# Full-width row broadcast with its row buffer rehomed, a shorter layer-norm square sum, and retimed tensor-engine steps and low-part splits in the mixer

A Trainium2 kernel in raw Bass, reviewed for correctness before it was run.

## The reference

~~~python
import math
import jax, jax.numpy as jnp
from jax import lax
import numpy as np
D_MODEL = 2048
BATCH = 1
SEQ = 256
DEPTH = 1
DEC_BATCH = 8
DEC_SEQ = 4
PAST_LEN = 2048
PAGE_SIZE = 128
D_MIX = D_MODEL
D_MLSTM = D_MIX // 2
N_HEADS = 4
HEAD_DIM = D_MLSTM // N_HEADS
D_CONV = D_MIX - D_MLSTM
CONV_WIDTH = 31
D_FF = 5632
CHUNK = 64
EPS = 1e-6
FFN_RES = 0.5
D_IN = 4 * D_MLSTM + 2 * D_CONV + 2 * N_HEADS
kernel_name = "hymba_mlstm_conformerconv_macaron_step"
def rmsnorm(x, g):
    xf = x.astype(jnp.float32)
    y = xf * lax.rsqrt(jnp.mean(xf * xf, axis=-1, keepdims=True) + EPS)
    return (y * g.astype(jnp.float32)).astype(x.dtype)
def layernorm(x, g, b):
    xf = x.astype(jnp.float32)
    mu = jnp.mean(xf, axis=-1, keepdims=True)
    var = jnp.mean(jnp.square(xf - mu), axis=-1, keepdims=True)
    y = (xf - mu) * lax.rsqrt(var + EPS)
    return (y * g.astype(jnp.float32) + b.astype(jnp.float32)).astype(x.dtype)
def swiglu(x, w_gate, w_up, w_down):
    return (jax.nn.silu(x @ w_gate) * (x @ w_up)) @ w_down
def mlstm_chunkwise(q, k, v, ig, lf, C0, n0, m0):
    B, T, H, Dh = q.shape
    L = math.gcd(T, CHUNK)
    nc = T // L
    def to_chunks(a):
        return jnp.moveaxis(a.reshape((B, nc, L) + a.shape[2:]), 1, 0)
    mask = jnp.tril(jnp.ones((L, L), dtype=bool))
    def step(carry, inp):
        C, n, m = carry
        qc, kc, vc, igc, lfc = inp
        bt = jnp.cumsum(lfc, axis=1).transpose(0, 2, 1)
        it = igc.transpose(0, 2, 1)
        D = bt[..., :, None] - bt[..., None, :] + it[..., None, :]
        D = jnp.where(mask, D, -jnp.inf)
        inter = bt + m[..., None]
        m_t = jnp.maximum(inter, jnp.max(D, axis=-1))
        w_intra = jnp.exp(D - m_t[..., None])
        w_inter = jnp.exp(inter - m_t)
        s = jnp.einsum('blhd,bshd->bhls', qc, kc) * w_intra
        num = (jnp.einsum('bhls,bshd->blhd', s, vc)
               + jnp.einsum('blhd,bhde->blhe', qc, C) * w_inter.transpose(0, 2, 1)[..., None])
        den = jnp.sum(s, axis=-1) + jnp.einsum('blhd,bhd->bhl', qc, n) * w_inter
        denom = jnp.maximum(jnp.abs(den), jnp.exp(-m_t))
        h = num / denom.transpose(0, 2, 1)[..., None]
        m_new = m_t[..., -1]
        g_state = jnp.exp(bt[..., -1] + m - m_new)
        g_keys = jnp.exp(bt[..., -1:] - bt + it - m_new[..., None])
        C_new = g_state[..., None, None] * C + jnp.einsum('bhs,bshd,bshe->bhde', g_keys, kc, vc)
        n_new = g_state[..., None] * n + jnp.einsum('bhs,bshd->bhd', g_keys, kc)
        return (C_new, n_new, m_new), h
    xs = (to_chunks(q), to_chunks(k), to_chunks(v), to_chunks(ig), to_chunks(lf))
    (C, n, m), hs = lax.scan(step, (C0, n0, m0), xs)
    h = jnp.moveaxis(hs, 0, 1).reshape(B, T, H, Dh)
    return h, C, n, m
def conformer_conv(a, b, conv_state, w_dw, b_dw, g_ln, b_ln):
    u = a * jax.nn.sigmoid(b)
    up = jnp.concatenate([conv_state.astype(u.dtype), u], axis=1)
    y = lax.conv_general_dilated(up, w_dw[:, None, :].astype(u.dtype), window_strides=(1,),
                                 padding='VALID', dimension_numbers=('NWC', 'WIO', 'NWC'),
                                 feature_group_count=D_CONV) + b_dw
    y = jax.nn.silu(layernorm(y, g_ln, b_ln))
    return y, up[:, -(CONV_WIDTH - 1):, :]
def layer(x, C0, n0, m0, conv0, p):
    B, T, _ = x.shape
    x = x + FFN_RES * rmsnorm(swiglu(rmsnorm(x, p['g_ffn1_pre']), p['w_ffn1_gate'], p['w_ffn1_up'],
                                     p['w_ffn1_down']), p['g_ffn1_post'])
    h = rmsnorm(x, p['g_mix_pre'])
    proj = h @ p['w_in']
    sizes = [D_MLSTM] * 4 + [D_CONV] * 2 + [N_HEADS] * 2
    cuts = np.cumsum(sizes)[:-1].tolist()
    q, k, v, o, ga, gb, ig, fg = jnp.split(proj, cuts, axis=-1)
    f32 = jnp.float32
    qh = q.astype(f32).reshape(B, T, N_HEADS, HEAD_DIM)
    kh = k.astype(f32).reshape(B, T, N_HEADS, HEAD_DIM) * (HEAD_DIM ** -0.5)
    vh = v.astype(f32).reshape(B, T, N_HEADS, HEAD_DIM)
    i_pre = ig.astype(f32) + p['b_igate'].astype(f32)
    log_f = jax.nn.log_sigmoid(fg.astype(f32) + p['b_fgate'].astype(f32))
    hm, C, n, m = mlstm_chunkwise(qh, kh, vh, i_pre, log_f, C0.astype(f32), n0.astype(f32), m0.astype(f32))
    hm = (jax.nn.sigmoid(o.astype(f32)) * hm.reshape(B, T, D_MLSTM)).astype(x.dtype)
    hc, conv_new = conformer_conv(ga, gb, conv0, p['w_dw'], p['b_dw'], p['g_conv_ln'], p['b_conv_ln'])
    mix = jnp.concatenate([hm, hc.astype(x.dtype)], axis=-1) @ p['w_out']
    x = x + rmsnorm(mix, p['g_mix_post'])
    x = x + FFN_RES * rmsnorm(swiglu(rmsnorm(x, p['g_ffn2_pre']), p['w_ffn2_gate'], p['w_ffn2_up'],
                                     p['w_ffn2_down']), p['g_ffn2_post'])
    return x, C, n, m, conv_new
def setup_inputs(seed: int = 0) -> dict:
    key = jax.random.key(seed)
    ks = iter(jax.random.split(key, 40))
    nrm = lambda shape, s: jax.random.normal(next(ks), shape, jnp.float32) * s
    gain = lambda shape: 1.0 + nrm(shape, 0.05)
    Lr = DEPTH
    b_f = jnp.broadcast_to(jnp.linspace(3.0, 6.0, N_HEADS, dtype=jnp.float32), (Lr, N_HEADS)) + nrm((Lr, N_HEADS), 0.01)
    return {
        "x_prompt": nrm((BATCH, SEQ, D_MODEL), 1.0),
        "x_sample": nrm((DEC_BATCH, DEC_SEQ, D_MODEL), 1.0),
        "state_mlstm_C": nrm((Lr, DEC_BATCH, N_HEADS, HEAD_DIM, HEAD_DIM), 0.1),
        "state_mlstm_n": nrm((Lr, DEC_BATCH, N_HEADS, HEAD_DIM), 0.1),
        "state_mlstm_m": nrm((Lr, DEC_BATCH, N_HEADS), 1.0),
        "state_conv": nrm((Lr, DEC_BATCH, CONV_WIDTH - 1, D_CONV), 0.5),
        "g_ffn1_pre": gain((Lr, D_MODEL)),
        "w_ffn1_gate": nrm((Lr, D_MODEL, D_FF), D_MODEL ** -0.5),
        "w_ffn1_up": nrm((Lr, D_MODEL, D_FF), D_MODEL ** -0.5),
        "w_ffn1_down": nrm((Lr, D_FF, D_MODEL), D_FF ** -0.5),
        "g_ffn1_post": gain((Lr, D_MODEL)),
        "g_mix_pre": gain((Lr, D_MODEL)),
        "w_in": nrm((Lr, D_MODEL, D_IN), D_MODEL ** -0.5),
        "b_igate": nrm((Lr, N_HEADS), 0.1),
        "b_fgate": b_f,
        "w_dw": nrm((Lr, CONV_WIDTH, D_CONV), CONV_WIDTH ** -0.5),
        "b_dw": nrm((Lr, D_CONV), 0.02),
        "g_conv_ln": gain((Lr, D_CONV)),
        "b_conv_ln": nrm((Lr, D_CONV), 0.02),
        "w_out": nrm((Lr, D_MIX, D_MODEL), D_MIX ** -0.5),
        "g_mix_post": gain((Lr, D_MODEL)),
        "g_ffn2_pre": gain((Lr, D_MODEL)),
        "w_ffn2_gate": nrm((Lr, D_MODEL, D_FF), D_MODEL ** -0.5),
        "w_ffn2_up": nrm((Lr, D_MODEL, D_FF), D_MODEL ** -0.5),
        "w_ffn2_down": nrm((Lr, D_FF, D_MODEL), D_FF ** -0.5),
        "g_ffn2_post": gain((Lr, D_MODEL)),
    }
def reference(x_prompt, x_sample, state_mlstm_C, state_mlstm_n, state_mlstm_m, state_conv,
              g_ffn1_pre, w_ffn1_gate, w_ffn1_up, w_ffn1_down, g_ffn1_post,
              g_mix_pre, w_in, b_igate, b_fgate, w_dw, b_dw, g_conv_ln, b_conv_ln, w_out, g_mix_post,
              g_ffn2_pre, w_ffn2_gate, w_ffn2_up, w_ffn2_down, g_ffn2_post):
    sdt = state_mlstm_C.dtype
    Bp = x_prompt.shape[0]
    xp, xs = x_prompt, x_sample
    Cp_l, np_l, mp_l, cp_l = [], [], [], []
    Cs_l, ns_l, ms_l, cs_l = [], [], [], []
    for l in range(DEPTH):
        p = {
            'g_ffn1_pre': g_ffn1_pre[l], 'w_ffn1_gate': w_ffn1_gate[l], 'w_ffn1_up': w_ffn1_up[l],
            'w_ffn1_down': w_ffn1_down[l], 'g_ffn1_post': g_ffn1_post[l],
            'g_mix_pre': g_mix_pre[l], 'w_in': w_in[l], 'b_igate': b_igate[l], 'b_fgate': b_fgate[l],
            'w_dw': w_dw[l], 'b_dw': b_dw[l], 'g_conv_ln': g_conv_ln[l], 'b_conv_ln': b_conv_ln[l],
            'w_out': w_out[l], 'g_mix_post': g_mix_post[l],
            'g_ffn2_pre': g_ffn2_pre[l], 'w_ffn2_gate': w_ffn2_gate[l], 'w_ffn2_up': w_ffn2_up[l],
            'w_ffn2_down': w_ffn2_down[l], 'g_ffn2_post': g_ffn2_post[l],
        }
        C0 = jnp.zeros((Bp, N_HEADS, HEAD_DIM, HEAD_DIM), jnp.float32)
        n0 = jnp.zeros((Bp, N_HEADS, HEAD_DIM), jnp.float32)
        m0 = jnp.zeros((Bp, N_HEADS), jnp.float32)
        conv0 = jnp.zeros((Bp, CONV_WIDTH - 1, D_CONV), xp.dtype)
        xp, Cp, npp, mp, cp = layer(xp, C0, n0, m0, conv0, p)
        xs, Cs, ns, ms, cs = layer(xs, state_mlstm_C[l], state_mlstm_n[l], state_mlstm_m[l], state_conv[l], p)
        Cp_l.append(Cp.astype(sdt)); np_l.append(npp.astype(sdt)); mp_l.append(mp.astype(sdt)); cp_l.append(cp.astype(sdt))
        Cs_l.append(Cs.astype(sdt)); ns_l.append(ns.astype(sdt)); ms_l.append(ms.astype(sdt)); cs_l.append(cs.astype(sdt))
    return (xp, xs,
            jnp.stack(Cp_l), jnp.stack(np_l), jnp.stack(mp_l), jnp.stack(cp_l),
            jnp.stack(Cs_l), jnp.stack(ns_l), jnp.stack(ms_l), jnp.stack(cs_l))
_drawn_inputs = setup_inputs
def setup_inputs(seed=0):
    import zlib
    import numpy as np
    out = dict(_drawn_inputs(seed))
    spreads = {}
    factors = {'b_dw': 3.473, 'b_conv_ln': 7.614, 'g_ffn2_post': 3.455}
    for name, (base, spread) in spreads.items():
        noise = np.random.default_rng([zlib.crc32(name.encode()), seed]).standard_normal(out[name].shape)
        drawn = base * np.exp(spread * noise) if base else spread * noise
        out[name] = __import__('jax').numpy.asarray(drawn.astype(out[name].dtype))
    for name, factor in factors.items():
        out[name] = (out[name] * factor).astype(out[name].dtype)
    return out
~~~

## The kernel before

This version passed the check below.

Parts that the change does not touch are left out, as marked.

~~~python
from contextlib import ExitStack
import concourse.bass as bass
import concourse.mybir as mybir
import numpy as np
F32 = mybir.dt.float32
F32R = mybir.dt.float32r
ALU = mybir.AluOpType
ACT = mybir.ActivationFunctionType
AX_X = mybir.AxisListType.X
P = 128
D_MODEL = 2048
D_FF = 5632
SEQ = 256
NB, NT = 8, 4
NS = NB * NT
TOK = SEQ + NS
H, DH = 4, 256
DC = DH // P
D_MLSTM = H * DH
D_CONV = D_MODEL - D_MLSTM
TAPS = 31
HIST = TAPS - 1
EPS = 1e-6
XC = D_MODEL // P
CC = D_CONV // P
CH = 8
SLOTS = 4
PIECE = CH * P
FF_HALVES = (24, 20)
HEAD_TILES = 12
LOOK = 3
SQ_BUFS = 2
START_SPLITS = {2: 3, 3: 4, 4: 6, 5: 7, 6: 9, 7: 10, 8: 12, 9: 14}
X_GROUPS = ((0, 1), (1, 2), (2, 4), (4, 6), (6, 8), (8, 12), (12, 16))
NEXT_SPLITS = {4: 5, 5: 8, 6: 10, 7: 12, 8: 14, 9: 15}
NEXT_LOW = {4: 7, 5: 9, 6: 11, 7: 13, 8: 15, 9: 16, 10: 16, 11: 16}
LAST_GROUPS = ((0, 2), (2, 6), (6, 9), (9, 11))
LAST_POOL = ((11, 13), (13, 15), (15, 16))
LAST_BANK = 5
BLOCKS = (0, P, TOK - P)
FIRST = 5
UP_PIECES = [2 * n * XC // CH for n in FF_HALVES]
DOWN_PIECES = [XC * n // CH for n in FF_HALVES]
FFN_PIECES = sum(UP_PIECES) + sum(DOWN_PIECES)
FFN_TILES = sum(2 * n + XC for n in FF_HALVES)
GATE_P, GATE_T = FFN_PIECES, FFN_TILES
HEAD_P, HEAD_T = GATE_P + XC // CH, GATE_T + 1
OUT_P, OUT_T = HEAD_P + H * HEAD_TILES * XC // CH, HEAD_T + H * HEAD_TILES
FFN2_P, FFN2_T = OUT_P + XC * XC // CH, OUT_T + XC
PIECES = FFN2_P + FFN_PIECES
GAINS = ("g_ffn1_pre", "g_ffn1_post", "g_mix_pre", "g_mix_post", "g_ffn2_pre", "g_ffn2_post")
V_TAP = len(GAINS) * XC
V_BDW = V_TAP + CC * TAPS
V_GLN = V_BDW + CC
V_BLN = V_GLN + CC
VEC = V_BLN + CC
R_BM, R_EM, R_GK, R_WI, ROWS = 0, TOK, 2 * TOK, 3 * TOK, 3 * TOK + NS
HI_AT, LO_AT = 64, 96
PADT = 1 + SEQ + NB * (1 + NT)
UP_W = HIST + SEQ + NB * (HIST + NT)
DEC_AT = HIST + SEQ
DEC_W = HIST + NT
NEW_C = UP_W - SEQ
MIX = H * HEAD_TILES * XC // CH
CONV_AT = (0, 20, 44, 68)
KEYS_AT = (8, 32, 56, 80)
GATE_O_AT = (28, 52, 76, 92)
TAP_PAIRS = (4, 3, 3, 4)
TAPS_FROM = (13, 10, 10, 10)
LATE = (3, 0, 0, 3)
MIX_FROM = (FIRST - 1) * XC // CH
DVE_LO = {h + k for h in KEYS_AT[1:3] for k in (12, 13, 14, 20, 21)} | {h + k for h in KEYS_AT[:1] for k in (18, 20, 23)} | {87, 99}
Q_GROUP = 4
def tile_kinds():
    kinds = [None] * (H * HEAD_TILES)
    for h in range(H):
        for n, kind in enumerate(("a0", "b0", "a1", "b1")):
            kinds[CONV_AT[h] // 2 + n] = (h, kind)
        for n, kind in enumerate(("k0", "k1", "v0", "v1", "q0", "q1")):
            kinds[KEYS_AT[h] // 2 + n] = (h, kind)
        for n, kind in enumerate(("o0", "o1")):
            kinds[GATE_O_AT[h] // 2 + n] = (h, kind)
    return kinds
TILE_KINDS = tile_kinds()
def tile_of(h, kind):
    return HEAD_T + TILE_KINDS.index((h, kind))
SPARE_BANK = {4: 5, 5: 6, 6: 7, 7: 4, GATE_T: 5, tile_of(0, "k0"): 6, tile_of(0, "k1"): 7,
# ... lines 88 to 100 left out
class Chain:
    def __init__(self, eng, sem):
        self.eng, self.sem, self.base, self.k, self.i, self.per = eng, sem, 0, 0, None, 0
    def link(self, ins):
        ins.then_inc(self.sem, 1)
        self.k += 1
# ... lines 107 to 112 left out
def hybrid_layer_kernel(nc, stream, x_in, vecs, gate_vec, c_in, n_in, conv_in,
                        y_out, cp_out, np_out, cs_out, ns_out, m_out, conv_out):
    with ExitStack() as ctx:
        def sb(name, shape, dt=F32):
            return ctx.enter_context(nc.sbuf_tensor(name, shape, dt))
        def sem(name):
            return ctx.enter_context(nc.semaphore(name))
# ... lines 120 to 153 left out
        mh = place("mh", [P, D_MLSTM // P, TOK], F32R)
        ml = place("ml", [P, D_MLSTM // P, TOK], F32R)
        qkvo = place("qkvo", [P, 4, DC, TOK])
        yc = place("yc", [P, CC, TOK])
        c_at = arena[0]
        C = place("C", [P, NB, DC, DH])
        lfb = place("lfb", [H, PADT], F32, c_at)
        lfm = place("lfm", [H, PADT], F32, c_at + pad_bytes)
        igp = place("igp", [H, PADT], F32, c_at + 2 * pad_bytes)
        one = place("one", [H, PADT], F32, c_at + 3 * pad_bytes)
        mrun = place("mrun", [H, PADT], F32, c_at + 4 * pad_bytes)
        cpr = place("cpr", [P, DC, DH])
        rows_at = arena[0]
        rows = place("rows", [H, ROWS])
        rows2 = place("rows2", [P, ROWS], F32R, rows_at)
        bc = place("bc", [P, ROWS])
        vtok = place("vtok", [P, 2, DH])
        ktg = place("ktg", [P, 2, DH])
        k4 = place("k4", [P, DH], F32R)
        v4 = place("v4", [P, DH], F32R)
        vs = place("vs", [P, DH])
        wt = place("wt", [P, SEQ + P + NS])
        st = place("st", [P, SEQ + P + NS])
        col = place("col", [P, 6, H])
        qw = place("qw", [P, DC, 2, NS])
        assert arena[0] <= y_end, (arena, y_end)
        arena[0] = y_end
        gt = place("gt", [H, 5, TOK], F32, arena[0])
        rows_hi = place("rows_hi", [H, ROWS], F32R, arena[0])
        vm = place("vm", [P, NB, DH], F32R)
        upad_at = arena[0]
        upad = place("upad", [P, 2, UP_W])
        prod_at = arena[0]
        prod = place("prod", [P, NT, NB, TAPS])
        lnb = place("lnb", [P, 7, TOK], F32, upad_at)
        assert upad_at + 4 * 7 * TOK <= arena[0]
        mask4 = place("mask4", [P, 4, NB], F32, prod_at)
        n0 = place("n0", [P, H, DC, NB])
        nns = place("nns", [P, H, DC, NB])
        nnp = place("nnp", [P, H, DC])
        nred = place("nred", [P, DC, NB])
        ntmp = place("ntmp", [P, DC, NB])
# ... lines 196 to 206 left out
        psum = ctx.enter_context(nc.psum_tensor("bank", [P, 8, 512], F32))
# ... lines 208 to 219 left out
        sq_ready, ssq_added, ssq_clear = sem("sq_ready"), sem("ssq_added"), sem("ssq_clear")
        xsq_ready, xsq_sum, t_ready = sem("xsq_ready"), sem("xsq_sum"), sem("t_ready")
        norm_sum, norm_sd = sem("norm_sum"), sem("norm_sd")
        norm_fac, norm_row, rstd_ready, rpost_ready = (sem("norm_fac"), sem("norm_row"), sem("rstd_ready"),
                                                       sem("rpost_ready"))
        y_scaled, y_new, y_pool, pool_t = sem("y_scaled"), sem("y_new"), sem("y_pool"), sem("pool_t")
        sig_ready, gated, h_f32, h_hi, h_ready = (sem("sig_ready"), sem("gated"), sem("h_f32"),
                                                  sem("h_hi"), sem("h_ready"))
        dve_chain, pool_chain = sem("dve_chain"), sem("pool_chain")
        pads_ready, gf_ready, az_ready, e_ready, ln_ready = (sem("pads_ready"), sem("gf_ready"), sem("az_ready"),
                                                             sem("e_ready"), sem("ln_ready"))
        args_ready, rows_ready, m_ready = sem("args_ready"), sem("rows_ready"), sem("m_ready")
        rows_split_hi, rows_split_lo = sem("rows_split_hi"), sem("rows_split_lo")
        rowsT_done, colT_done, bc_ready, col_ready = (sem("rowsT_done"), sem("colT_done"), sem("bc_ready"),
                                                      sem("col_ready"))
        hist_landed, sigb_ready, u_ready = sem("hist_landed"), sem("sigb_ready"), sem("u_ready")
        tap_chain, red_ready, prod_ready = sem("tap_chain"), sem("red_ready"), sem("prod_ready")
        conv_done, ysum_added = sem("conv_done"), sem("ysum_added")
        w_exp, w_ready, wz_ready, mask_ready = sem("w_exp"), sem("w_ready"), sem("wz_ready"), sem("mask_ready")
        tr_done, dec_hi, dec_lo, vm_ready, tr_evicted = (sem("tr_done"), sem("dec_hi"), sem("dec_lo"),
                                                         sem("vm_ready"), sem("tr_evicted"))
        kv4_ready = sem("kv4_ready")
        qw_ready, den_ready = sem("qw_ready"), sem("den_ready")
        qc_done, qc_evicted, cu_done, cu_evicted = (sem("qc_done"), sem("qc_evicted"), sem("cu_done"),
                                                    sem("cu_evicted"))
# ... lines 245 to 317 left out
        def _(pe):
# ... lines 319 to 378 left out
            def feature_sums():
                pe.matmul(bank[4][:, 0:TOK], ones[:, :], y[:, 0, :], start=True, stop=True).then_inc(norm_sum, 1)
            def token_sums(src, first, last):
                for c, lo in enumerate(BLOCKS):
                    mm = pe.matmul(bank[4][:, c:c + 1], src[:, lo:lo + P], ones[:, 0:1],
                                   start=first and c == 0, stop=last, skip_group_check=True)
                if last:
                    mm.then_inc(norm_sum, 1)
            def post_norm(stage, banks):
                pe.wait_ge(ssq_added, SQ_BUFS + (XC - 1) * (stage + 1))
# ... lines 389 to 393 left out
                for b in banks:
                    for c, (lo, n) in enumerate(((0, P), (P, P), (2 * P, NS))):
                        mm = pe.matmul(bank[b][:, lo:lo + n], nfac[:, c:c + 1].broadcast_to([P, P]),
                                       ident[:, P - n:P], start=True, stop=True)
                    mm.then_inc(norm_row, 1)
            def down(T, g, tiles, n_chunks, tper, gper, i, h_from, half):
                for f in range(tiles * n_chunks):
# ... lines 401 to 440 left out
            post_norm(0, (4,))
            keep_warm(6)
            project_first(GATE_T, GATE_P, XC)
            def broadcast_rows(h):
                if h == 0:
                    pe.wait_ge(args_ready, 1)
                    pe.wait_ge(rows_ready, 5)
                    pe.wait_ge(tile_evicted, tile_of(0, "k1") + 1)
                else:
                    pe.wait_ge(hm_ready, 2 * h)
                    pe.wait_ge(cu_evicted, (NB + 1) * h)
                half = ROWS // 2
                own = pick[HI_AT:LO_AT + H, h:h + 1].broadcast_to([LO_AT + H - HI_AT, P])
                both = rows2[HI_AT:LO_AT + H, :]
                pe.wait_ge(rows_split_hi, 2)
                pe.wait_ge(rows_split_lo, 1)
                pe.matmul(bank[5][:, 0:half], own, both[:, 0:half], start=True, stop=True).then_inc(rowsT_done, 1)
                pe.matmul(bank[6][:, 0:half], own, both[:, half:ROWS], start=True, stop=True).then_inc(rowsT_done, 1)
                if h == 0:
                    I4 = ident[0:H, 0:H]
                    for t in range(2):
                        pe.matmul(bank[7][:, 4 * t:4 * t + 4], rowc[:, t * P:(t + 1) * P], I4, start=True, stop=True)
                        pe.matmul(bank[7][:, 8 + 4 * t:12 + 4 * t], rows[:, R_GK + t * P:R_GK + (t + 1) * P], I4,
                                  start=True, stop=True)
                    for j in range(P // NS):
                        pe.matmul(bank[7][NS * j:NS * (j + 1), 16:20], rowc[:, SEQ:TOK], I4,
                                  start=True, stop=True, tile_position=(0, NS * j))
                        mm = pe.matmul(bank[7][NS * j:NS * (j + 1), 20:24], rows[:, R_GK + SEQ:R_GK + TOK], I4,
                                       start=True, stop=True, tile_position=(0, NS * j))
                    mm.then_inc(colT_done, 1)
            def to_token_major(h):
                pe.wait_ge(kv4_ready, h + 1)
# ... lines 473 to 475 left out
                for j, src in enumerate((2, 1)):
                    for c in range(DC):
                        mm = pe.transpose(bank[7][:, (2 * j + c) * P:(2 * j + c + 1) * P],
                                          kv4[:, src - 1, c, :], ident[:, :])
                mm.then_inc(tr_done, 1)
                pe.wait_ge(bc_ready, 2 * h + 2)
                for b, src in ((5, 2), (6, 1)):
                    for t in range(2):
                        for c in range(DC):
                            mm = pe.transpose(bank[b][:, (2 * t + c) * P:(2 * t + c + 1) * P],
                                              qkvo[:, src, c, t * P:(t + 1) * P], ident[:, :])
                    mm.then_inc(tr_done, 1)
            def scores(h):
                pe.wait_ge(tile_evicted, tile_of(h, "q1") + 1)
                pe.wait_ge(dec_lo, h + 1)
                k, q = qkvo[:, 1, :, :], qkvo[:, 0, :, :]
                for lo, n, s, m, l in ((0, SEQ, 0, P, 0), (SEQ, P, P, P, P), (SEQ + P, NS, SEQ, NS, SEQ)):
                    for c in range(DC):
                        mm = pe.matmul(bank[7][0:m, lo:lo + n], k[:, c, s:s + m], q[:, c, l:l + n], start=(c == 0),
                                       stop=(c == DC - 1))
                mm.then_inc(sc_done, 1)
            def query_memory(h):
                pe.wait_ge(c_landed, 16 * (h + 1))
                pe.wait_ge(qw_ready, h + 1)
                pe.wait_ge(conv_done, 2 * h + 2)
                if h == H - 1:
                    pe.wait_ge(ln_t, CC)
                for r in range(NB // Q_GROUP):
                    for c in range(DC):
                        for j in range(Q_GROUP):
                            mm = pe.matmul(bank[4][NS * j:NS * (j + 1), 0:DH], qw[:, c, r, :],
                                           C[:, r * Q_GROUP + j, c, :], start=(r + c == 0),
                                           stop=(r == NB // Q_GROUP - 1 and c == DC - 1), skip_group_check=True,
                                           tile_position=(0, NS * j))
                mm.then_inc(qc_done, 1)
            def denominators(h):
                pe.wait_ge(st_ready, h + 1)
# ... lines 513 to 535 left out
            def update_memory(h, b):
# ... lines 537 to 543 left out
                for c in range(DC):
                    if b < NB:
                        mm = pe.matmul(out[:, c * DH:(c + 1) * DH], k4[:, c * P:(c + 1) * P], vm[:, b, :],
                                       start=True, stop=True)
                    else:
                        for t in range(2):
                            mm = pe.matmul(out[:, c * DH:(c + 1) * DH], ktg[:, t, c * P:(c + 1) * P],
                                           vtok[:, t, :], start=(t == 0), stop=(t == 1))
                mm.then_inc(cu_done, 1)
            def ln_mean():
                pe.wait_ge(ysum_added, 2 * H)
                pe.matmul(bank[4][:, 0:TOK], ones[:, :], ysum[:, :], start=True, stop=True).then_inc(ln_sum, 1)
            def ln_squares():
                pe.wait_ge(ln_pair, 2)
                for c in range(CC // 2):
                    mm = pe.matmul(bank[4][:, 0:TOK], ones[:, :], lnb[:, c, :], start=(c == 0), stop=(c == CC // 2 - 1))
                mm.then_inc(ln_sqsum, 1)
            updates = {(16, 1): 0, (16, 4): 1, (16, 7): 2, (17, 2): 3, (17, 5): 4, (18, 0): 5, (18, 3): 6, (18, 6): 7,
                       (19, 1): 8}
            def between(p, j):
                for h in range(H):
                    k = p - KEYS_AT[h]
                    late = LATE[h] > 0
                    if (k, j) == (6, 2):
                        broadcast_rows(h)
                    if (k, j) == (9, 2):
                        to_token_major(h)
                    if (k, j) == (13, 1):
                        scores(h)
                    if (k, j) == ((16, 1) if late else (14, 1)):
                        query_memory(h)
                    if (k, j) == (14, 5):
                        denominators(h)
                    if (k, j) == ((17, 5) if late else (15, 5)):
                        attend(h)
                    b = updates.get((k - LATE[h], j))
                    if b is not None:
                        update_memory(h, b)
                if (p, j) == (MIX_FROM, CH - 1):
                    pe.wait_ge(xsq_sum, 2)
                    feature_sums()
                if (p, j) == (89, 0):
                    ln_mean()
                if (p, j) == (92, 2):
                    ln_squares()
            for p in range(MIX_FROM, MIX):
                T, g = HEAD_T + p // 2, HEAD_P + p
                if p % 2 == 0:
                    tile_start(T, 0, None)
                piece_start(g, 0, None)
                for j in range(CH):
                    k = p % 2 * CH + j
                    last = multiply(T, g, j, k, xh, xl, k == 0, k == XC - 1)
                    if j == CH - 1:
# ... lines 598 to 657 left out
        def _(act):
            def split_hi(g, per=0, i=None):
# ... lines 660 to 662 left out
                if g >= SLOTS or i is not None:
                    act.wait_ge(piece_done, at(g - 3, per, i))
                act.activation(whi[:, g % SLOTS, :], raw[:, g % SLOTS, :], ACT.Copy).then_inc(hi_ready, 1)
            def load_table(k, func):
                act.activation(warm[:, k:k + 1], ones[:, 0:1], func)
# ... lines 668 to 675 left out
            def x_operands(g, pre, n_new, splits):
                for c in range(XC):
# ... lines 678 to 680 left out
                    act.wait_ge(x_new, n_new + c + 1)
                    act.activation(xh[:, c, :], x[:, c, :], ACT.Copy, scale=gain(pre, c)).then_inc(x_hi, 1)
                    act.activation(y[:, c, :], x[:, c, :], ACT.Square).then_inc(xsq_ready, 1)
            def first_operands():
# ... lines 685 to 690 left out
                def high(c):
                    group = [a <= c < b for a, b in X_GROUPS].index(True)
                    act.wait_ge(x_landed[group], 16)
                    act.activation(xh[:, c, :], x[:, c, :], ACT.Copy, scale=gain("g_ffn1_pre", c)).then_inc(x_hi, 1)
                def square(c):
                    act.activation(y[:, c, :], x[:, c, :], ACT.Square).then_inc(xsq_ready, 1)
                act.wait_ge(first_landed, 16)
                act.activation(whi[:, 0, 0:FIRST * P], raw[:, 0, 0:FIRST * P], ACT.Copy).then_inc(first_hi, 1)
                act.wait_ge(gain_landed, 16)
                high(0)
                high(1)
                act.wait_ge(landed[0], 16)
                act.activation(whi[:, 0, FIRST * P:PIECE], raw[:, 0, FIRST * P:PIECE], ACT.Copy).then_inc(hi_ready, 1)
                split_hi(1)
                for c in range(2, XC):
# ... lines 706 to 713 left out
            def ffn(g, T, f_from, sq_from, norm_at):
                for half, n in enumerate(FF_HALVES):
                    def gate_up(i, T, f, k, before, after):
# ... lines 717 to 724 left out
                        act.wait_ge(h_f32, at(f + 1, 2, i))
                        act.activation(hh[:, k, :], scr[:, 4, :], ACT.Copy).then_inc(h_hi, 1)
                    if half == 0:
                        load_table(norm_at, ACT.Sqrt)
# ... lines 729 to 752 left out
            def down_body(g, T, tiles, n, per, i, half, sq_from, d0, norm_at):
                t = 0
                for p in range(per):
                    split_hi(g + p + LOOK, per, i)
                    if (p + 1) * CH >= (t + 1) * n:
                        if half == 1:
# ... lines 759 to 772 left out
                            elif c == XC - 1:
                                act.activation(y[:, c, :], src, ACT.Copy).then_inc(tile_evicted, 1)
                        t += 1
            first_operands()
# ... lines 777 to 783 left out
            def gate_logs():
                act.wait_ge(gf_ready, 1)
                act.activation(g_az, g_f, ACT.Abs).then_inc(az_ready, 1)
                act.wait_ge(az_ready, 1)
                act.activation(g_e, g_az, ACT.Exp, scale=-1.0).then_inc(e_ready, 1)
                act.wait_ge(e_ready, 1)
                act.activation(bank[4][0:H, 0:TOK], g_e, ACT.Ln, bias=ones[0:H, 0:1]).then_inc(ln_ready, 1)
            def gate_rows():
                act.wait_ge(args_ready, 1)
# ... lines 793 to 795 left out
                act.activation(rows[:, R_GK:R_GK + SEQ], rowc[:, 0:SEQ], ACT.Exp, bias=rows[:, SEQ - 1:SEQ])\
                   .then_inc(rows_ready, 1)
                act.activation(rows[:, R_GK + SEQ:R_GK + TOK], g_arg[:, 0:NS], ACT.Exp).then_inc(rows_ready, 1)
                act.activation(rows[:, R_WI:ROWS], g_wi[:, 0:NS], ACT.Exp).then_inc(rows_ready, 1)
                act.wait_ge(rows_ready, 5)
                act.activation(rows_hi[:, :], rows[:, :], ACT.Copy).then_inc(rows_split_hi, 1)
                act.activation(rows2[HI_AT:HI_AT + H, :], rows[:, :], ACT.Copy).then_inc(rows_split_hi, 1)
            def conv_part(h, c):
                if h == 0 and c == 9:
# ... lines 805 to 818 left out
            def head_part(h, k):
# ... lines 820 to 822 left out
                if k == 7:
# ... lines 824 to 827 left out
                    for n in range(2):
                        act.wait_ge(rowsT_done, 2 * h + n + 1)
                        act.activation(bc[:, n * half:(n + 1) * half], bank[5 + n][:, 0:half], ACT.Copy)\
                           .then_inc(bc_ready, 1)
# ... lines 832 to 850 left out
                if k == 10:
# ... lines 852 to 855 left out
                    act.activation(v4[:, :], bank[7][:, 0:DH], ACT.Copy, scale=col[:, 5, h:h + 1])
                    act.activation(k4[:, :], bank[7][:, DH:2 * DH], ACT.Copy).then_inc(dec_hi, 1)
                if k == 11:
                    act.wait_ge(tr_done, 3 * h + 3)
# ... lines 860 to 875 left out
                if k == (16 if LATE[h] else 15):
                    act.wait_ge(qc_done, h + 1)
                    if h:
                        act.wait_ge(mix_ready, 2 * h)
                    act.activation(qct[:, :], bank[4][:, 0:DH], ACT.Copy).then_inc(qc_evicted, 1)
                if k == 20 + LATE[h]:
                    act.wait_ge(cu_evicted, (NB + 1) * (h + 1))
                    act.dma_start(cs_out[h], C[:, :, :, :]).then_inc(cs_stored, 16)
                    act.dma_start(cp_out[h], cpr[:, :, :]).then_inc(cp_stored, 16)
            def gate_part(h, o):
# ... lines 886 to 891 left out
                if o in ((7, 7) if h == H - 1 else (5, 7)):
                    for e in (0, 1) if h == H - 1 else ((o - 5) // 2,):
                        act.wait_ge(hm_ready, 2 * h + e + 1)
                        act.activation(mh[:, h * DC + e, :], hm[:, e, :], ACT.Copy).then_inc(hm_hi, 1)
            def ln_part(p):
                if p == 90:
                    act.wait_ge(conv_stored, 16 * H)
                    act.wait_ge(u_ready, 2 * H)
                    act.wait_ge(ln_cent, 1)
                    act.activation(lnb[:, 0:4, :], yc[:, 0:4, :], ACT.Square).then_inc(ln_sq, 1)
                    act.wait_ge(ln_cent, 2)
                    act.activation(lnb[:, 4:7, :], yc[:, 4:7, :], ACT.Square).then_inc(ln_sq, 1)
                    act.activation(scr[:, 0, :], yc[:, 7, :], ACT.Square).then_inc(ln_sq, 1)
                if p == 93:
# ... lines 906 to 912 left out
                           .then_inc(ln_sig, 1)
                if p in (97, 98):
                    n = p - 97
                    act.wait_ge(piece_done, OUT_P)
                    act.wait_ge(ln_silu, 4 * (n + 1))
                    act.activation(xh[:, 4 * n:4 * n + 4, :], yc[:, 4 * n:4 * n + 4, :], ACT.Copy).then_inc(ln_hi, 1)
            for p in range(MIX_FROM, MIX + 8):
                split_hi(HEAD_P + p + LOOK)
                if p == MIX_FROM:
                    load_table(2, ACT.Sqrt)
                    pre_root(2)
                    load_table(7, ACT.Exp)
                    wide = ones[HI_AT:LO_AT + H, 0:1].broadcast_to([LO_AT + H - HI_AT, ROWS])
                    act.activation(rows2[HI_AT:LO_AT + H, :], wide, ACT.Copy, scale=0.0)
                if p == 9:
                    gate_logs()
                if p == 12:
                    gate_rows()
                    act.wait_ge(m_ready, 1)
                    act.dma_start(C[:, :, :, :], c_in[0]).then_inc(c_landed, 16)
                    act.dma_start(m_out[:, 0:NT], mout[:, 0:NT]).then_inc(m_stored, 16)
                    act.dma_start(m_out[:, NT:1 + NB], mout[:, NT:1 + NB]).then_inc(m_stored, 16)
                ln_part(p)
                for h in range(H):
                    conv_part(h, p - CONV_AT[h])
                    head_part(h, p - KEYS_AT[h])
# ... lines 939 to 960 left out
            act.activation(sq[:, 1, :], last, ACT.Square).then_inc(sq_ready, 1)
            act.activation(y[:, XC - 1, :], last, ACT.Copy).then_inc(tile_evicted, 1)
            post_root(3, 1.0)
            split_hi(FFN2_P + 3)
# ... lines 965 to 969 left out
            act.wait_ge(norm_row, 4)
            act.activation(rpost[:, :], bank[5][:, 0:TOK], ACT.Copy).then_inc(rpost_ready, 1)
        @block.vector
        def _(dve):
# ... lines 974 to 1011 left out
            def residual(g, stage, T, post, pre, n_x, n_new):
                dve.wait_ge(norm_row, stage + 1)
                for c in range(XC + 1):
                    if c < XC:
# ... lines 1016 to 1025 left out
                        dve.wait_ge(t_ready, n_new + c + 1)
                        dve.tensor_tensor(x[:, c, :], t, x[:, c, :], ALU.add).then_inc(x_new, 1)
                    if c:
                        x_lo(pre, c - 1, n_x)
# ... lines 1030 to 1032 left out
            def last_residual():
                dve.wait_ge(norm_row, 3)
                dve.wait_ge(y_scaled, LAST_GROUPS[-1][1])
                for n, (a, b) in enumerate(LAST_GROUPS):
# ... lines 1037 to 1040 left out
                    link(dve.tensor_tensor(t, y[:, a:b, :], row, ALU.mult))
                    dve.tensor_tensor(x[:, a:b, :], t, x[:, a:b, :], ALU.add).then_inc(y_new, 1)
            def square_tree(k):
                dve.wait_ge(xsq_ready, k)
# ... lines 1045 to 1116 left out
            def evict(p):
                h, kind = TILE_KINDS[p // 2 - 1]
                T = HEAD_T + p // 2 - 1
# ... lines 1120 to 1142 left out
            first_operands()
            square_tree(XC)
            ffn(0, 0, 0, 0)
            post_factor(1)
            residual(GATE_P, 0, GATE_T, "g_ffn1_post", "g_mix_pre", XC, 0)
            square_tree(2 * XC)
            m0 = gv[:, 2:2 + NB].rearrange("h (b t) -> h b t", t=1)
            dve.wait_ge(small_landed, 32)
            dve.wait_ge(pads_ready, 2)
            dve.tensor_copy(resets(igp), m0)
            dve.tensor_reduce(mask[:, :], mask4[:, :, :].rearrange("p j b -> p b j"), AX_X, ALU.add)\
               .then_inc(mask_ready, 1)
            own = slice(HI_AT, LO_AT + H)
            dve.tensor_tensor(pick[own, :], ident[own, HI_AT:HI_AT + H], ident[own, LO_AT:LO_AT + H], ALU.add)
            pre_factor(2)
            dve.wait_ge(rstd_ready, 2)
            dve.wait_ge(piece_done, HEAD_P + MIX_FROM)
            gates, raw_f, raw_i = bank[tile_bank(GATE_T)], bank[4][0:H, 0:TOK], bank[tile_bank(GATE_T)][0:H, 0:TOK]
            log_f, b_run = bank[4][0:H, 0:TOK], bank[tile_bank(GATE_T)][0:H, 0:PADT]
            bm_dec = bank[4][0:H, 0:NS].rearrange("h (b t) -> h b t", b=NB)
            link(dve.tensor_tensor(raw_f, gates[32:32 + H, 0:TOK], rstd[32:32 + H, :], ALU.mult))
            dve.tensor_scalar(g_f, raw_f, gv[:, 1:2], None, ALU.add).then_inc(gf_ready, 1)
            dve.tensor_tensor(raw_i, raw_i, rstd[0:H, :], ALU.mult).then_inc(tile_evicted, 1)
            dve.wait_ge(tile_evicted, GATE_T + 1)
            for k in range(2):
                dve.tensor_scalar(padded(igp, k), compact(raw_i, k), gv[:, 0:1], None, ALU.add)
# ... lines 1169 to 1184 left out
            dve.tensor_tensor(g_wi[:, 0:NS].rearrange("h (b t) -> h b t", b=NB), bm_dec,
                              m0.broadcast_to([H, NB, NT]), ALU.add).then_inc(args_ready, 1)
            dve.tensor_copy(mout[:, 0:1], mrun[:, SEQ:SEQ + 1])
            dve.tensor_copy(mout[:, 1:1 + NB].rearrange("h (b t) -> h b t", t=1),
# ... lines 1189 to 1202 left out
            def conv_decode(h):
                for j in range(2):
# ... lines 1205 to 1211 left out
                    y_dec = yc[:, n, SEQ:TOK].rearrange("p (b t) -> p t b", t=NT)
                    dve.tensor_reduce(y_dec, prod[:, :, :, :], AX_X, ALU.add).then_inc(red_ready, 1)
                for j in range(2):
                    n = 2 * h + j
# ... lines 1216 to 1232 left out
            def head_part(h, k):
                late = LATE[h] > 0
                if k == 4 and h == 0:
                    dve.wait_ge(rows_split_hi, 1)
                    dve.wait_ge(wz_ready, 1)
                    dve.tensor_tensor(rows2[LO_AT:LO_AT + H, :], rows[:, :], rows_hi[:, :].bitcast(F32), ALU.subtract)\
                       .then_inc(rows_split_lo, 1)
                if k == 7 and h == 0:
                    dve.wait_ge(colT_done, 1)
# ... lines 1242 to 1253 left out
                if k == 12:
# ... lines 1255 to 1268 left out
                    link(last)
                    dve.tensor_tensor(qwn[:, 0, :], qwn[:, 0, :], qwn[:, 1, :], ALU.add).then_inc(qw_ready, 1)
                if k == 13:
                    dve.wait_ge(sc_done, h + 1)
# ... lines 1273 to 1286 left out
                for b in ((0, 1, 2), (3, 4), (5, 6, 7), (8,))[first] if 0 <= first < 4 else ():
                    dve.wait_ge(cu_done, (NB + 1) * h + b + 1)
                    src = bank[4 if b % 2 else 7][:, :]
                    if b < NB:
                        Cb = C[:, b, :, :].rearrange("p c e -> p (c e)")
                        g_st = bc[:, R_WI + b * NT + NT - 1:R_WI + (b + 1) * NT]
                        dve.scalar_tensor_tensor(out=Cb, in0=Cb, scalar=g_st, in1=src, op0=ALU.mult,
                                                 op1=ALU.add).then_inc(cu_evicted, 1)
                    else:
                        if h:
# ... lines 1297 to 1300 left out
            def new_normaliser(h):
# ... lines 1302 to 1306 left out
                link(dve.tensor_reduce(nred[:, :, :].rearrange("p c b -> p (c b)"),
                                       scr[:, 5:7, SEQ:TOK].rearrange("p c (b t) -> p c b t", b=NB), AX_X, ALU.add))
                dve.tensor_tensor(nns[:, h, :, :], ntmp[:, :, :], nred[:, :, :], ALU.add).then_inc(nn_ready, 1)
            def gate_part(h, o):
                late = h == H - 1
# ... lines 1312 to 1321 left out
                                          ALU.subtract).then_inc(mix_ready, 1)
            def ln_part(p):
                mean = bank[4][:, 0:TOK]
                if p == 89:
                    dve.wait_ge(ln_sum, 1)
                    for n in range(2):
                        dve.scalar_tensor_tensor(out=yc[:, 4 * n:4 * n + 4, :],
                                                 in0=mean.unsqueeze(1).broadcast_to([P, 4, TOK]), scalar=-1.0 / D_CONV,
                                                 in1=yc[:, 4 * n:4 * n + 4, :], op0=ALU.mult, op1=ALU.add)\
                           .then_inc(ln_cent, 1)
                if p == 91:
                    dve.wait_ge(ln_sq, 3)
                    dve.tensor_tensor(lnb[:, 0:3, :], lnb[:, 0:3, :], lnb[:, 4:7, :], ALU.add).then_inc(ln_pair, 1)
                    dve.tensor_tensor(lnb[:, 3, :], lnb[:, 3, :], scr[:, 0, :], ALU.add).then_inc(ln_pair, 1)
                if p == 93:
                    dve.wait_ge(ln_sqsum, 1)
                    dve.wait_ge(sigb_ready, 2 * H)
                    dve.tensor_scalar(scr[:, 1, :], mean, 1.0 / D_CONV, EPS, ALU.mult, ALU.add).then_inc(ln_var, 1)
                if p == 94:
                    dve.wait_ge(ln_sd, 1)
                    link(dve.reciprocal(mean, scr[:, 2, :]))
                    for c in range(CC):
                        dve.scalar_tensor_tensor(out=yc[:, c, :], in0=yc[:, c, :],
                                                 scalar=vec[:, V_GLN + c:V_GLN + c + 1], in1=mean,
                                                 op0=ALU.mult, op1=ALU.mult).then_inc(ln_t, 1)
                if p in (95, 96):
                    for c in range(4 * (p - 95), 4 * (p - 94)):
                        dve.wait_ge(ln_sig, c + 1)
                        sig = lnb[:, c, :] if c < 7 else scr[:, 0, :]
                        dve.scalar_tensor_tensor(out=yc[:, c, :], in0=yc[:, c, :],
                                                 scalar=vec[:, V_BLN + c:V_BLN + c + 1], in1=sig,
                                                 op0=ALU.add, op1=ALU.mult).then_inc(ln_silu, 1)
                if p in (97, 98):
                    n = p - 97
# ... lines 1356 to 1396 left out
        def _(pool):
# ... lines 1398 to 1408 left out
            def add_sq(stage, t, per=0, i=None):
                pool.wait_ge(sq_ready, at(XC * stage + t + 1, per, i))
                pool.tensor_tensor(ssq[:, :], ssq[:, :], sq[:, t % 2, :], ALU.add).then_inc(ssq_added, 1)
                pool.wait_ge(ssq_added, at(SQ_BUFS + (XC - 1) * stage + t + 1, per, i))
            def ffn(g, T, f_from, stage, k):
# ... lines 1414 to 1444 left out
            def down_body(g, tiles, n, per, i, half, stage, d0):
                t = 0
                for p in range(per):
                    split_lo(g + p + LOOK, per, i)
                    if (p + 1) * CH >= (t + 1) * n:
                        if half == 1 and d0 + t < XC - 1:
                            add_sq(stage, d0 + t)
                        t += 1
            pool.memset(ident[:, :], 0.0).then_inc(pool_chain, 1)
            pool.memset(ones[:, :], 1.0).then_inc(ssq_added, SQ_BUFS)
            pool.memset(eps[:, 0:1], EPS)
            pool.memset(eps[:, 1:2], 4.0 * EPS)
# ... lines 1457 to 1481 left out
            def conv_part(h, c):
# ... lines 1483 to 1493 left out
                if c == TAPS_FROM[h] + -(-TAPS // TAP_PAIRS[h]) + 1:
                    for j in range(2):
                        pool.wait_ge(conv_done, 2 * h + j + 1)
                        pool.tensor_tensor(ysum[:, :], ysum[:, :], yc[:, 2 * h + j, :], ALU.add).then_inc(ysum_added, 1)
                        pool.wait_ge(ysum_added, 2 * h + j + 1)
            def head_part(h, k):
# ... lines 1500 to 1579 left out
def kernel(**inputs):
# ... lines 1581 to 1621 left out
    args = {k: nc.dram_tensor(k, v.shape, F32, kind="ExternalInput").ap() for k, v in arrays.items()}
    args |= {k: nc.dram_tensor(k, s, F32, kind="ExternalOutput").ap() for k, s in outs.items()}
# ... lines 1624 to 1638 left out
~~~

## The change

The change makes the row-broadcast matmul contract over all 128 partitions. `rows2` is zero-filled everywhere, `pick` is built full height, and the fp32 `rows` move out from under `rows2` into the scratch area shared with `gt` and `vm`. The layer-norm square sum is folded to a single slice on the vector engine, so the tensor engine issues one fp32 matmul instead of four. Some transposes, scores and the mean matmul are issued a few steps later. Several late low-part weight splits move between the pool and vector engines to balance load.

~~~diff
--- before.py
+++ after.py
@@ -68,9 +68,9 @@
 TAP_PAIRS = (4, 3, 3, 4)
 TAPS_FROM = (13, 10, 10, 10)
 LATE = (3, 0, 0, 3)
 MIX_FROM = (FIRST - 1) * XC // CH
-DVE_LO = {h + k for h in KEYS_AT[1:3] for k in (12, 13, 14, 20, 21)} | {h + k for h in KEYS_AT[:1] for k in (18, 20, 23)} | {87, 99}
+DVE_LO = {h + k for h in KEYS_AT[1:3] for k in (12, 13, 14, 20, 21)} | {h + k for h in KEYS_AT[:1] for k in (18, 20, 23)} | {87, 92, 95, 96, 97, 98, 100}
 Q_GROUP = 4
 def tile_kinds():
     kinds = [None] * (H * HEAD_TILES)
     for h in range(H):
@@ -162,11 +162,9 @@
         igp = place("igp", [H, PADT], F32, c_at + 2 * pad_bytes)
         one = place("one", [H, PADT], F32, c_at + 3 * pad_bytes)
         mrun = place("mrun", [H, PADT], F32, c_at + 4 * pad_bytes)
         cpr = place("cpr", [P, DC, DH])
-        rows_at = arena[0]
-        rows = place("rows", [H, ROWS])
-        rows2 = place("rows2", [P, ROWS], F32R, rows_at)
+        rows2 = place("rows2", [P, ROWS], F32R)
         bc = place("bc", [P, ROWS])
         vtok = place("vtok", [P, 2, DH])
         ktg = place("ktg", [P, 2, DH])
         k4 = place("k4", [P, DH], F32R)
@@ -179,8 +177,9 @@
         assert arena[0] <= y_end, (arena, y_end)
         arena[0] = y_end
         gt = place("gt", [H, 5, TOK], F32, arena[0])
         rows_hi = place("rows_hi", [H, ROWS], F32R, arena[0])
+        rows = place("rows", [H, ROWS], F32, arena[0])
         vm = place("vm", [P, NB, DH], F32R)
         upad_at = arena[0]
         upad = place("upad", [P, 2, UP_W])
         prod_at = arena[0]
@@ -228,9 +227,9 @@
         dve_chain, pool_chain = sem("dve_chain"), sem("pool_chain")
         pads_ready, gf_ready, az_ready, e_ready, ln_ready = (sem("pads_ready"), sem("gf_ready"), sem("az_ready"),
                                                              sem("e_ready"), sem("ln_ready"))
         args_ready, rows_ready, m_ready = sem("args_ready"), sem("rows_ready"), sem("m_ready")
-        rows_split_hi, rows_split_lo = sem("rows_split_hi"), sem("rows_split_lo")
+        rows_zero, rows_split_hi, rows_split_lo = sem("rows_zero"), sem("rows_split_hi"), sem("rows_split_lo")
         rowsT_done, colT_done, bc_ready, col_ready = (sem("rowsT_done"), sem("colT_done"), sem("bc_ready"),
                                                       sem("col_ready"))
         hist_landed, sigb_ready, u_ready = sem("hist_landed"), sem("sigb_ready"), sem("u_ready")
         tap_chain, red_ready, prod_ready = sem("tap_chain"), sem("red_ready"), sem("prod_ready")
@@ -449,14 +448,13 @@
                 else:
                     pe.wait_ge(hm_ready, 2 * h)
                     pe.wait_ge(cu_evicted, (NB + 1) * h)
                 half = ROWS // 2
-                own = pick[HI_AT:LO_AT + H, h:h + 1].broadcast_to([LO_AT + H - HI_AT, P])
-                both = rows2[HI_AT:LO_AT + H, :]
+                own = pick[:, h:h + 1].broadcast_to([P, P])
                 pe.wait_ge(rows_split_hi, 2)
                 pe.wait_ge(rows_split_lo, 1)
-                pe.matmul(bank[5][:, 0:half], own, both[:, 0:half], start=True, stop=True).then_inc(rowsT_done, 1)
-                pe.matmul(bank[6][:, 0:half], own, both[:, half:ROWS], start=True, stop=True).then_inc(rowsT_done, 1)
+                pe.matmul(bank[5][:, 0:half], own, rows2[:, 0:half], start=True, stop=True).then_inc(rowsT_done, 1)
+                pe.matmul(bank[6][:, 0:half], own, rows2[:, half:ROWS], start=True, stop=True).then_inc(rowsT_done, 1)
                 if h == 0:
                     I4 = ident[0:H, 0:H]
                     for t in range(2):
                         pe.matmul(bank[7][:, 4 * t:4 * t + 4], rowc[:, t * P:(t + 1) * P], I4, start=True, stop=True)
@@ -553,23 +551,21 @@
             def ln_mean():
                 pe.wait_ge(ysum_added, 2 * H)
                 pe.matmul(bank[4][:, 0:TOK], ones[:, :], ysum[:, :], start=True, stop=True).then_inc(ln_sum, 1)
             def ln_squares():
-                pe.wait_ge(ln_pair, 2)
-                for c in range(CC // 2):
-                    mm = pe.matmul(bank[4][:, 0:TOK], ones[:, :], lnb[:, c, :], start=(c == 0), stop=(c == CC // 2 - 1))
-                mm.then_inc(ln_sqsum, 1)
+                pe.wait_ge(ln_pair, 1)
+                pe.matmul(bank[4][:, 0:TOK], ones[:, :], lnb[:, 0, :], start=True, stop=True).then_inc(ln_sqsum, 1)
             updates = {(16, 1): 0, (16, 4): 1, (16, 7): 2, (17, 2): 3, (17, 5): 4, (18, 0): 5, (18, 3): 6, (18, 6): 7,
                        (19, 1): 8}
             def between(p, j):
                 for h in range(H):
                     k = p - KEYS_AT[h]
                     late = LATE[h] > 0
                     if (k, j) == (6, 2):
                         broadcast_rows(h)
-                    if (k, j) == (9, 2):
+                    if (k, j) == (9, 5):
                         to_token_major(h)
-                    if (k, j) == (13, 1):
+                    if (k, j) == (13, 1 if h else 3):
                         scores(h)
                     if (k, j) == ((16, 1) if late else (14, 1)):
                         query_memory(h)
                     if (k, j) == (14, 5):
@@ -581,9 +577,9 @@
                         update_memory(h, b)
                 if (p, j) == (MIX_FROM, CH - 1):
                     pe.wait_ge(xsq_sum, 2)
                     feature_sums()
-                if (p, j) == (89, 0):
+                if (p, j) == (89, 3):
                     ln_mean()
                 if (p, j) == (92, 2):
                     ln_squares()
             for p in range(MIX_FROM, MIX):
@@ -921,10 +917,10 @@
                 if p == MIX_FROM:
                     load_table(2, ACT.Sqrt)
                     pre_root(2)
                     load_table(7, ACT.Exp)
-                    wide = ones[HI_AT:LO_AT + H, 0:1].broadcast_to([LO_AT + H - HI_AT, ROWS])
-                    act.activation(rows2[HI_AT:LO_AT + H, :], wide, ACT.Copy, scale=0.0)
+                    act.activation(rows2[:, :], ones[:, 0:1].broadcast_to([P, ROWS]), ACT.Copy, scale=0.0)\
+                       .then_inc(rows_zero, 1)
                 if p == 9:
                     gate_logs()
                 if p == 12:
                     gate_rows()
@@ -1151,10 +1147,9 @@
             dve.wait_ge(pads_ready, 2)
             dve.tensor_copy(resets(igp), m0)
             dve.tensor_reduce(mask[:, :], mask4[:, :, :].rearrange("p j b -> p b j"), AX_X, ALU.add)\
                .then_inc(mask_ready, 1)
-            own = slice(HI_AT, LO_AT + H)
-            dve.tensor_tensor(pick[own, :], ident[own, HI_AT:HI_AT + H], ident[own, LO_AT:LO_AT + H], ALU.add)
+            dve.tensor_tensor(pick[:, :], ident[:, HI_AT:HI_AT + H], ident[:, LO_AT:LO_AT + H], ALU.add)
             pre_factor(2)
             dve.wait_ge(rstd_ready, 2)
             dve.wait_ge(piece_done, HEAD_P + MIX_FROM)
             gates, raw_f, raw_i = bank[tile_bank(GATE_T)], bank[4][0:H, 0:TOK], bank[tile_bank(GATE_T)][0:H, 0:TOK]
@@ -1330,10 +1325,12 @@
                                                  in1=yc[:, 4 * n:4 * n + 4, :], op0=ALU.mult, op1=ALU.add)\
                            .then_inc(ln_cent, 1)
                 if p == 91:
                     dve.wait_ge(ln_sq, 3)
-                    dve.tensor_tensor(lnb[:, 0:3, :], lnb[:, 0:3, :], lnb[:, 4:7, :], ALU.add).then_inc(ln_pair, 1)
-                    dve.tensor_tensor(lnb[:, 3, :], lnb[:, 3, :], scr[:, 0, :], ALU.add).then_inc(ln_pair, 1)
+                    dve.tensor_tensor(lnb[:, 0:3, :], lnb[:, 0:3, :], lnb[:, 4:7, :], ALU.add)
+                    link(dve.tensor_tensor(lnb[:, 3, :], lnb[:, 3, :], scr[:, 0, :], ALU.add))
+                    link(dve.tensor_tensor(lnb[:, 0:2, :], lnb[:, 0:2, :], lnb[:, 2:4, :], ALU.add))
+                    dve.tensor_tensor(lnb[:, 0, :], lnb[:, 0, :], lnb[:, 1, :], ALU.add).then_inc(ln_pair, 1)
                 if p == 93:
                     dve.wait_ge(ln_sqsum, 1)
                     dve.wait_ge(sigb_ready, 2 * H)
                     dve.tensor_scalar(scr[:, 1, :], mean, 1.0 / D_CONV, EPS, ALU.mult, ALU.add).then_inc(ln_var, 1)
~~~

## The check

The check is the build for the chip, then a run in the instruction-level simulator with its race detector on. The run must end, and the outputs must be finite and agree with the reference within bounds. The ways it can end:

A. it passes
B. a data race: two accesses to the same memory (SBUF, PSUM or DRAM) that nothing orders, a PSUM bank conflict among them
C. a semaphore race: a wait that different increments can meet, or an increment or clear that is not ordered with a wait and can change what the wait sees
D. deadlock or hang: instructions wait on each other for ever, whether the build finds the cycle, the simulator stops, or the run times out
E. NaN or inf turns up in an output or on the way
F. wrong values: finite, but they differ from the reference by more than the check allows
G. a read of memory that was never written or still holds another tile's data, or an access out of bounds
H. the build refuses the kernel: no space, an operand or instruction that the hardware rules do not allow, or a check of the builder such as low-precision accumulation
I. the chip stops the program with an error

## The review, before the run

**SBUF placement of `rows` (highest risk).** The body of `place` is not shown, so its rule must be read from its uses. `lnb` is placed at `upad_at` and followed by `assert upad_at + 4 * 7 * TOK <= arena[0]`. That assert means something only if an explicit address does not advance the arena. The numbers agree: `upad` takes 4464 bytes and `prod` 3968, 8432 in all. Seven `lnb` rows take 8064 and an eighth would not fit, which is why the eighth square lives in `scr[:, 0, :]`.

By that rule `gt`, `rows_hi`, the new `rows` and `vm` all start at `y_end`. Before the change this was sound. `rows_hi` was written only after `rows_ready` reached 5, when `g_arg` and `g_wi` were dead, and `vm` comes later.

Now `rows` and `rows_hi` are both `[H, ROWS]` with 4-byte elements at one address, so they are the same 3584 bytes on partitions 0-3. Both are live during the split. In `gate_rows`:

- `act.activation(rows_hi[:, :], rows[:, :], ACT.Copy)` rounds the rows in place.
- `act.activation(rows2[HI_AT:HI_AT + H, :], rows[:, :], ACT.Copy)` follows at once and reads those bytes, with no wait between the two.

Before, these were two reads of one buffer. Now the second is a read-after-write on ScalarE. The file guards such pairs elsewhere: `act.wait_ge(az_ready, 1)`, `act.wait_ge(e_ready, 1)`, `act.wait_ge(rows_ready, 5)`. The race detector should report this pair.

Even if it did not, the vector engine's `rows - rows_hi` at k == 4 would subtract a buffer from itself. The low rows would be zero, and only float32r-rounded values would be broadcast and exponentiated.

**`rows` over `gt`.** If the five `g_` slices follow their order of use, `R_WI` starts at byte 3456, which is `g_arg[:, 0:NS]`. That slice is read one ScalarE instruction before `rows[:, R_WI:ROWS]` is written. This is write-after-read in program order, less doubtful than the pair above. `g_f`, `g_az` and `g_e` should be dead by `args_ready`.

**`rows2` zero fill.** Its address is unchanged and its reserved size was already 3584 bytes per partition. By size it lies over the first chunks of `y`, whose chunk 0 `feature_sums` reads. The fill follows `pre_root(2)`, which should wait for that sum. Nothing shown waits on `rows_zero`, but the HI copy stands behind `act.wait_ge(rows_ready, 5)`, whose increments come from ScalarE activations issued after the fill, and the LO write waits for `rows_split_hi`. Safe.

**`pick`.** The sum of two `ident` column blocks is zero outside partitions 64-67 and 96-99, so contracting 128 partitions gives the same result over finite zeros. Safe if `pick` has 128 partitions.

**Layer-norm squares.** The first add has no increment, but the next add is linked behind it on the same in-order engine. The third reads slices 0-3 after that link, and the fourth is linked behind the third. `ln_pair` gets one increment and `ln_squares` waits for 1. Slice 0 ends with all eight squares. Safe.

**Moved tensor-engine steps.** `to_token_major`, `scores` and `ln_mean` keep their waits and stay before their dependants: scores for head 0 at (13, 3) precede `query_memory` and `denominators`. Bank 7 is still ordered by the same semaphores. Safe.

**`DVE_LO`.** Splits at 92, 95-98 and 100 go to the vector engine, and 99 goes to the pool. Piece p + 3 needs its slot freed by piece p - 1. At p = 98 that means piece 97 is done, while the low part for the second conv half is written at that same trip. ScalarE already has this order: `split_hi` comes before its `xh` copy at p = 98, and that passed. The choice of engine for each split is hidden but derives from the same set. A small chance of a cycle or miscount remains.

**Least trust:** `rows = place("rows", [H, ROWS], F32, arena[0])` directly under `rows_hi` with the same address expression.

Chances: A 0.11, B 0.74, C 0.02, D 0.03, E 0.01, F 0.06, G 0.01, H 0.02, I 0.00.

Forecast: B

## The result

The version failed with a data race.

~~~text
RaceCondition: Single-core race (core 0)
WRITE(rows_77) without proper synchronization with prior op READ(gt_75) which is Activation instruction #474, but this WRITE is only synchronized with Activation instructions through #466.
Prior Instruction I-9499 : ACT Activation out=[dt.float32@rows_77_set+832:[[896, 4], [1, 32]]] in=[dt.float32@gt_75_set+864:[[1440, 4], [1, 32]], 0, 1, 0] func=ActivationFunctionType.Exp  update:S[rows_ready]++1
Current Instruction I-9500 : ACT Activation out=[dt.float32@rows_77_set+864:[[896, 4], [1, 32]]] in=[dt.float32@gt_75_set+1152:[[1440, 4], [1, 32]], 0, 1, 0] func=ActivationFunctionType.Exp  update:S[rows_ready]++1
~~~

## The repair

A later version passed the same check. Against the failing version:

~~~diff
--- before.py
+++ after.py
@@ -172,27 +172,28 @@
         vs = place("vs", [P, DH])
         wt = place("wt", [P, SEQ + P + NS])
         st = place("st", [P, SEQ + P + NS])
         col = place("col", [P, 6, H])
         qw = place("qw", [P, DC, 2, NS])
         assert arena[0] <= y_end, (arena, y_end)
         arena[0] = y_end
         gt = place("gt", [H, 5, TOK], F32, arena[0])
         rows_hi = place("rows_hi", [H, ROWS], F32R, arena[0])
-        rows = place("rows", [H, ROWS], F32, arena[0])
         vm = place("vm", [P, NB, DH], F32R)
         upad_at = arena[0]
         upad = place("upad", [P, 2, UP_W])
         prod_at = arena[0]
         prod = place("prod", [P, NT, NB, TAPS])
         lnb = place("lnb", [P, 7, TOK], F32, upad_at)
         assert upad_at + 4 * 7 * TOK <= arena[0]
         mask4 = place("mask4", [P, 4, NB], F32, prod_at)
+        rows = place("rows", [H, ROWS], F32, prod_at)
+        assert prod_at + 4 * ROWS <= arena[0]
         n0 = place("n0", [P, H, DC, NB])
         nns = place("nns", [P, H, DC, NB])
         nnp = place("nnp", [P, H, DC])
         nred = place("nred", [P, DC, NB])
         ntmp = place("ntmp", [P, DC, NB])
         mask = place("mask", [P, NB])
         qwn = place("qwn", [P, DC, NS])
         pick = place("pick", [P, H], F32R)
         gv = place("gv", [H, 2 + NB])
~~~

## Which parts matter

Each of these was run through the same check:

- only the part of the repair at lines 190 to 190 (from `n0 = place("n0", [P, H, DC, NB])`) of the failing version: passed the check

## Why

**The fault.** The change moves `rows` with `rows = place("rows", [H, ROWS], F32, arena[0])`. The two lines above it are `gt = place("gt", [H, 5, TOK], F32, arena[0])` and the placement of `rows_hi` with the same address expression. An explicit address does not advance the arena, so `gt`, `rows_hi` and `rows` start at the same byte on partitions 0 to 3.

**The arithmetic.** TOK is 256 + 32 = 288, so one `gt` slice is 288 elements and a `gt` row is 5 × 288 = 1440. ROWS is 3 × 288 + 32 = 896. These are the partition strides 1440 and 896 in the message.

The prior instruction reads `gt` at 864 = 3 × 288, which is `g_arg[:, 0:NS]`. It writes `rows` at 832, which is R_GK + SEQ = 576 + 256. The current instruction reads `gt` at 1152 = 4 × 288, which is `g_wi`. It writes `rows` at 864, which is R_WI, for 32 elements. With a common base, `rows` elements 864 to 895 are the same bytes as the `g_arg` elements just read.

**The order of events.** In `gate_rows` these are two adjacent lines:

- `act.activation(rows[:, R_GK + SEQ:R_GK + TOK], g_arg[:, 0:NS], ACT.Exp).then_inc(rows_ready, 1)`
- `act.activation(rows[:, R_WI:ROWS], g_wi[:, 0:NS], ACT.Exp).then_inc(rows_ready, 1)`

The first increments `rows_ready`, but the wait on it, `act.wait_ge(rows_ready, 5)`, comes only after the second. Nothing orders the write behind the read. The detector did not accept program order on ScalarE as an ordering here: it credits the write with Activation instructions only through #466, and the read is #474. In the earlier version `rows` lay at `rows_at`, away from `gt`, so no wait was needed here.

**A second fault in the same line.** `rows` also coincides with `rows_hi`. The Copy into `rows_hi` would rewrite `rows` in place, the next Copy would read it without a wait, and the vector engine's `rows - rows_hi` would subtract a buffer from itself. The run stopped before this could be reported.

**The repair.** The line that cures it is `rows = place("rows", [H, ROWS], F32, prod_at)`. It takes `rows` off the bytes of both `gt` and `rows_hi`, which removes the reported pair and the in-place rounding together. This is a cure and not a silencing, because the two buffers no longer share memory.

Its 3584 bytes fit in `prod`, which has 4 × 8 × 31 × 4 = 3968. They now overlap `mask4`, `prod` and `lnb` in address. The lines that use `prod` are partly left out, so the passing check is the evidence that those lifetimes are ordered.

The part at line 190 alone passed. With only that part, the old placement stays in the code, but the name `rows` is bound again to the new place. Deleting the old line is therefore tidying. The added `assert` only guards the size. The repair touches nothing else in the change: the full-height `rows2` and `pick`, the folded squares, the moved tensor-engine steps and `DVE_LO` all passed as they stand.

**Not settled.** A wait on `rows_ready` between the two activations might quiet this report, but it would leave the overlap with `rows_hi`; not run. No run shows whether lost low rows would exceed the check's bounds.

## On a chip

For the reported pair nothing shown settles it: the Trainium skill's PSUM page calls the ScalarE queue strict FIFO, and no page measures a write overtaking an earlier read on that engine. The same placement would do harm by the code alone, since `rows - rows_hi` would read one buffer twice and give zero low rows, so the broadcast would keep only the rounded part; how large that error would be is not shown.

## The review in hindsight

The forecast was right and so was the line: the review named the `rows` placement as deserving the least trust. The deciding step was to read from the `lnb` assert that an explicit address leaves the arena alone, and so to put `gt`, `rows_hi` and `rows` on one base.

It also computed the pair that was reported, "`R_WI` starts at byte 3456, which is `g_arg[:, 0:NS]`", but ranked it too low: "This is write-after-read in program order, less doubtful than the pair above." That gave program order on ScalarE more credit for a write-after-read than for the read-after-write. The code showed no wait in either pair. The `R_WI` write stands before `act.wait_ge(rows_ready, 5)`, so no wait covers the `g_arg` read either, and this pair comes first in `gate_rows`.

The `rows_hi` pair it expected is a sound reading of the code, but the run never reached it.

## What to carry to other kernels

When a buffer is moved onto scratch that others use, list every access to each sharer from the first write to the last read. Check that no sharer is written while another's value is still to be read, which no wait can mend, and look for a wait between each overlapping pair that includes a write, write-after-read included. The race detector did not take program order on ScalarE as that wait here. Work out overlaps in elements: here two buffers with different row layouts shared 896 elements on each of four partitions, and the reported pair met at one 32-element slice of them. Buffers given one address, here by repeating `arena[0]` before it advances, can also overlap each other, not only the old owner.
